# A change to a kernel

A Trainium2 kernel in Tile for eight cores. Each change is traced through the code before it is run; then its result is given, and at the end why.

## The inputs

From the reference program:

~~~python
D_MODEL = 1024
BATCH = 1
SEQ = 128
DEPTH = 2
DEC_BATCH = 1
DEC_SEQ = 512
PAST_LEN = 128
GRID_W = 64
N_MIXERS = 2
N_ATTN_LAYERS = (DEPTH + N_MIXERS - 1) // N_MIXERS
N_POOL_LAYERS = DEPTH // N_MIXERS
N_HEADS = 8
N_KV_HEADS = 2
HEAD_DIM = 128
GROUP = N_HEADS // N_KV_HEADS
QKV_DIM = (N_HEADS + 2 * N_KV_HEADS) * HEAD_DIM
ROPE_AXIS_DIM = HEAD_DIM // 2
ROPE_THETA = 10000.0
Q_BLOCK = 128
POOL_WINDOWS = (2, 4, 8, 16)
N_POOL_GROUPS = 4
POOL_GROUP_DIM = D_MODEL // N_POOL_GROUPS
PEER_HEADS = 8
PEER_N_KEYS = 128
PEER_N_EXPERTS = PEER_N_KEYS * PEER_N_KEYS
PEER_TOPK = 16
PEER_QUERY_DIM = 256
PEER_HALF = PEER_QUERY_DIM // 2
PEER_BLOCK = 128
EPS = 1e-6
kernel_name = "hybrid_dit_gqa_pool_peer_step"
_drawn_inputs = setup_float32
def setup_float32(seed: int = 0) -> dict:
    key = jax.random.key(0)
    ks = jax.random.split(key, 24)
    f32 = jnp.float32
    nrm = lambda k, shp: jax.random.normal(k, shp, f32)
    return {
        "x_prompt": nrm(ks[0], (BATCH, SEQ, D_MODEL)),
        "x_sample": nrm(ks[1], (DEC_BATCH, DEC_SEQ, D_MODEL)),
        "cache_k": nrm(ks[2], (DEC_BATCH, N_ATTN_LAYERS, PAST_LEN, N_KV_HEADS, HEAD_DIM)),
        "cache_v": nrm(ks[3], (DEC_BATCH, N_ATTN_LAYERS, PAST_LEN, N_KV_HEADS, HEAD_DIM)),
        "c": nrm(ks[4], (DEC_BATCH, D_MODEL)),
        "c_ctx": nrm(ks[5], (D_MODEL,)),
        "ada_w": nrm(ks[6], (DEPTH, D_MODEL, 6 * D_MODEL)) * (0.5 * D_MODEL ** -0.5),
        "ada_b": nrm(ks[7], (DEPTH, 6 * D_MODEL)) * 0.02,
        "norm_mix_g": 1.0 + 0.1 * nrm(ks[8], (DEPTH, D_MODEL)),
        "norm_ffn_g": 1.0 + 0.1 * nrm(ks[9], (DEPTH, D_MODEL)),
        "final_norm_g": 1.0 + 0.1 * nrm(ks[10], (D_MODEL,)),
        "attn_w_qkv": nrm(ks[11], (N_ATTN_LAYERS, D_MODEL, QKV_DIM)) * D_MODEL ** -0.5,
        "attn_q_norm_g": 1.0 + 0.1 * nrm(ks[12], (N_ATTN_LAYERS, HEAD_DIM)),
        "attn_k_norm_g": 1.0 + 0.1 * nrm(ks[13], (N_ATTN_LAYERS, HEAD_DIM)),
        "attn_w_o": nrm(ks[14], (N_ATTN_LAYERS, N_HEADS * HEAD_DIM, D_MODEL)) * (N_HEADS * HEAD_DIM) ** -0.5,
        "pool_w": nrm(ks[15], (N_POOL_LAYERS, N_POOL_GROUPS, POOL_GROUP_DIM, POOL_GROUP_DIM)) * POOL_GROUP_DIM ** -0.5,
        "pool_scale": 1.0 + 0.1 * nrm(ks[16], (N_POOL_LAYERS, D_MODEL)),
        "peer_wq": nrm(ks[17], (DEPTH, D_MODEL, PEER_HEADS * PEER_QUERY_DIM)) * D_MODEL ** -0.5,
        "peer_keys": nrm(ks[18], (DEPTH, PEER_HEADS, 2, PEER_N_KEYS, PEER_HALF)) * PEER_HALF ** -0.5,
        "peer_u": nrm(ks[19], (DEPTH, PEER_N_EXPERTS, D_MODEL)) * D_MODEL ** -0.5,
        "peer_v": nrm(ks[20], (DEPTH, PEER_N_EXPERTS, D_MODEL)),
    }
def setup_float32(seed=0):
    import zlib
    import numpy as np
    out = dict(_drawn_inputs(seed))
    spreads = {}
    factors = {'attn_q_norm_g': 2.679}
    for name, (base, spread) in spreads.items():
        noise = np.random.default_rng([zlib.crc32(name.encode()), seed]).standard_normal(out[name].shape)
        drawn = base * np.exp(spread * noise) if base else spread * noise
        out[name] = __import__('jax').numpy.asarray(drawn.astype(out[name].dtype))
    for name, factor in factors.items():
        out[name] = (out[name] * factor).astype(out[name].dtype)
    return out
def setup_inputs():
    return {k: jnp.asarray(v).astype(jnp.bfloat16) for k, v in setup_float32(0).items()}
~~~

## The kernel

This version passes the check below. Parts that the changes do not touch are left out, as marked.

~~~python
import numpy as np
import concourse.bass as bass
from concourse import mybir
from concourse.masks import make_identity
F32 = mybir.dt.float32
BF16 = mybir.dt.bfloat16
I32 = mybir.dt.int32
ACT = mybir.ActivationFunctionType
ALU = mybir.AluOpType
AX = mybir.AxisListType
GROUPS = [list(range(8))]
P = 128
D = 1024
DC = 8
NT = 640
TOK = 80
HT = TOK // 2
NPR = 16
EPS = 1e-6
RECTS = ((0, 1, 16), (1, 1, 8), (2, 2, 5), (4, 4, 3), (8, 8, 1))
NCAND = sum(na * nb for _, na, nb in RECTS)
# ... lines 22 to 38 left out
def rope_tables():
    n, half = 512, 32
    rows = n // 64
    row = np.repeat(np.arange(rows), 64).astype(np.float32)
# ... lines 43 to 49 left out
def pool_tables():
    out = np.zeros((8, 128, 3, 4, TOK), np.float32)
    for r in range(8):
        mine = own_tokens(r)
        index = {t: i for i, t in enumerate(mine)}
        edge = {}
        for o in range(8):
            if o == r:
                continue
            theirs = own_tokens(o)
            for i in range(16):
                edge[theirs[i]] = (1, o * 16 + i)
                edge[theirs[16 + i]] = (2, o * 16 + i)
        for c, (s, t) in enumerate(mine):
            n = 128 if s == 0 else 512
            for w, win in enumerate(WINDOWS):
                lo, hi = max(t - win // 2, 0), min(t + win // 2, n)
                for u in range(lo, hi):
                    if (s, u) in index:
                        out[r, index[(s, u)], 0, w, c] += 1.0 / (hi - lo)
                    else:
                        k, p = edge[(s, u)]
                        out[r, p, k, w, c] += 1.0 / (hi - lo)
                out[r, c, 0, w, c] -= 1.0
    return out
def kernel(tc, ins, outs):
    nc = tc.nc
    pid = nc.partition_id()
    kvh = pid // 4
    from contextlib import ExitStack
    with ExitStack() as es:
        cst = es.enter_context(tc.sbuf_pool(name="cst", bufs=1))
        wts = es.enter_context(tc.sbuf_pool(name="wts", bufs=1))
# ... lines 83 to 85 left out
        def bankpair():
            return psA.tile([P, 2, 512], F32, tag="A", name="pA")
# ... lines 88 to 90 left out
        def evac(out, in_):
            evac_turn[0] ^= 1
            if evac_turn[0]:
                nc.scalar.copy(out, in_)
            else:
                nc.vector.tensor_copy(out, in_)
        ident = cst.tile([P, P], BF16, name="ident")
        make_identity(nc, ident[:])
# ... lines 99 to 107 stand in the diff
        nc.vector.tensor_copy(iota_a[:], iota_i[:, 0:16].unsqueeze(2).to_broadcast([P, 16, 16]))
        iota_t = cst.tile([P, P, 8], BF16, name="iota_t")
        nc.vector.tensor_copy(iota_t[:], iota_i[:].unsqueeze(2).to_broadcast([P, P, 8]))
        code = cst.tile([P, NCAND], I32, name="code")
        at = 0
        for a0, na, nb in RECTS:
            nc.gpsimd.iota(
                code[:, at : at + na * nb].rearrange("p (a b) -> p a b", b=nb),
                pattern=[[16, na], [1, nb]], base=a0 * 16, channel_multiplier=0,
            )
            at += na * nb
# ... lines 119 to 212 stand in the diff
        nc.vector.tensor_copy(vec[:], pt[:, 0:P])
        sil = cst.tile([P, 2, DC], F32, name="sil")
        nc.scalar.activation(sil[:].rearrange("p a c -> p (a c)"), vec[:, 0:16], ACT.Silu)
        s4 = cst.tile([P, DC, 4], BF16, name="s4")
        silT = sil[:].rearrange("p a c -> p c a")
        nc.vector.tensor_copy(s4[:, :, 0:2], silT)
        nc.vector.tensor_tensor(s4[:, :, 2:4], silT, s4[:, :, 0:2], ALU.subtract)
        m_all = []
        def modulation_own(layer, aw):
            pm = bank()
            pmv = pm[:, 0:24].rearrange("p (b c) -> p b c", c=4)
            for b in range(6):
                for c in range(DC):
                    nc.tensor.matmul(pmv[:, b, :], aw[:, c, b * P : b * P + P], s4[:, c, :], start=c == 0, stop=c == DC - 1)
            ml = cst.tile([P, 6, 2], F32, name=f"ml{layer}")
            mb = cst.tile([P, 6, 2], F32, name=f"mb{layer}")
            nc.vector.tensor_tensor(
                mb[:], pmv[:, :, 0:2],
                vec[:, voff["ab"] + 6 * layer : voff["ab"] + 6 * layer + 6].unsqueeze(2).to_broadcast([P, 6, 2]), ALU.add)
            nc.vector.tensor_tensor(ml[:], pmv[:, :, 2:4], mb[:], ALU.add)
            return ml
        def modulation_gather(layer, ml):
            ma = cst.tile([P, 8, 12], F32, name=f"ma{layer}")
            with tc.collective(replica_groups=GROUPS, shared_outs=[ma[:]], sems=1) as cc:
                cc.remote_dma_broadcast_einops(ma[:], ml[:].rearrange("p b c -> p (b c)"), remote_sem=cc.sems[0], repeat="R p f -> S p R f")
                cc.wait_inc(cc.sems[0], 16, acquire=[ma[:]])
            m_all.append(ma[:].rearrange("p r (b c) -> p (r b) c", c=2))
        def mod(layer, k):
            return m_all[layer][:, k * DC : k * DC + DC, :]
        def expand(dst, src):
            nc.gpsimd.tensor_copy(dst[:, :, 0:NPR], src[:, :, 1:2].to_broadcast([P, DC, NPR]))
            nc.gpsimd.tensor_copy(dst[:, :, NPR:TOK], src[:, :, 0:1].to_broadcast([P, DC, TOK - NPR]))
        def scaled(layer, k, gkey, name):
            t = res.tile([P, DC, 2], F32, name=name)
            g = vec[:, voff[gkey] + DC * layer : voff[gkey] + DC * layer + DC].unsqueeze(2).to_broadcast([P, DC, 2])
            nc.gpsimd.tensor_scalar(t[:], mod(layer, k), 1.0, None, ALU.add)
            nc.gpsimd.tensor_tensor(t[:], t[:], g, ALU.mult)
            return t
        modulation_gather(0, modulation_own(0, adaw0))
# ... lines 252 to 262 stand in the diff
        for c in range(DC):
            pb = bank(BF16)
            for i in range(5):
                nc.tensor.transpose(pb[:, i * P : i * P + P], xt[:, i, c * P : c * P + P], ident[:])
            evac(hT[:, c, :], pb[:, 0:NT])
        x0 = att.tile([P, DC, TOK], F32, name="x0")
        pb = bank(BF16)
        for c in range(DC):
            nc.tensor.transpose(pb[:, c * TOK : c * TOK + TOK], xo[:, c * P : c * P + P], ident[0:TOK, 0:TOK])
# ... lines 272 to 277 stand in the diff
        SC = float(P) ** -0.5
        nc.vector.tensor_scalar(gq[:, 0, :], gqb[:, 0, :], SC, None, ALU.mult)
        nc.vector.tensor_copy(gq[:, 1, :], gqb[:, 1, :])
        ssq = att.tile([P, 5, 2], F32, name="ssq")
        sk1 = att.tile([P, 1], F32, name="sk1")
        qraw = att.tile([P, 5, 2, P], F32, name="qraw")
        vall = att.tile([P, 5, P], BF16, name="vall")
        nk = att.tile([P, 2, P], BF16, name="nk")
        nv = att.tile([P, 2, P], BF16, name="nv")
        k1raw = att.tile([P, P], F32, name="k1raw")
        for i in range(5):
            pa = bankpair()
            for c in range(DC):
                nc.tensor.matmul(pa[:, 0, 0:384], hT[:, c, i * P : i * P + P], wq_sb[:, c, 0:384], start=c == 0, stop=c == DC - 1)
# ... lines 292 to 308 stand in the diff
                dst = qb[:, 0, j, :] if i == 0 else qraw[:, i, j, :]
                nc.vector.scalar_tensor_tensor(dst, qraw[:, i, j, :], ssq[:, i, j : j + 1], gq[:, j, :], ALU.mult, ALU.mult)
        nc.vector.scalar_tensor_tensor(nk[:, 1, :], k1raw[:], sk1[:], gq[:, 1, :], ALU.mult, ALU.mult)
        nc.gpsimd.tensor_copy(nk[:, 0, :], qb[:, 0, 1, :])
        nc.gpsimd.tensor_copy(nv[:, 0, :], vall[:, 0, :])
        nc.sync.dma_start(outs[2].rearrange("a b t h d -> (a b t) h d"), nk[:])
        nc.sync.dma_start(outs[3].rearrange("a b t h d -> (a b t) h d"), nv[:])
        t1 = att.tile([P, 4, 2, P], F32, name="t1")
        t2 = att.tile([P, 4, 2, P], F32, name="t2")
        for j in range(2):
            nc.gpsimd.tensor_tensor(t1[:, :, j, :], qraw[:, 1:5, j, :], rope[:, 0, :, :], ALU.mult)
            for s in range(2):
                src = qraw[:, 1:5, j, :].rearrange("p i (b s f) -> p i b s f", b=2, s=2)[:, :, :, 1 - s, :]
                dst = t2[:, :, j, :].rearrange("p i (b s f) -> p i b s f", b=2, s=2)[:, :, :, s, :]
# ... lines 323 to 328 left out
        pb = bank(BF16)
# ... lines 330 to 332 left out
        pb = bank(BF16)
# ... lines 334 to 345 left out
        for i in range(5):
            pa = bankpair()
            pr = att.tile([P, NT], BF16, name="pr", bufs=2)
# ... lines 349 to 369 left out
        pa = bankpair()
        nc.tensor.matmul(pa[:, 1, 0:P], vall[:, 0, :], pTp[:], start=True, stop=True)
        for c in range(5):
            nc.tensor.matmul(pa[:, 0, :], cv[:] if c == 0 else vall[:, c, :], pTs[:, c, :, :], start=c == 0, stop=c == 4)
        nc.vector.tensor_copy(oS[:, :, 0:16], pa[:, 1, 0:P].rearrange("p (s t) -> p s t", s=8))
        po = pa[:, 0, :].rearrange("p (s t) -> p s t", s=8)
        nc.scalar.copy(oS[:, :, 16:24], po[:, :, 0:8])
        nc.scalar.copy(oS[:, :, 24:32], po[:, :, 56:64])
        nc.vector.tensor_copy(oS[:, :, 32:80], po[:, :, 8:56])
        oR = att.tile([P, 8, TOK], BF16, name="oR")
# ... lines 380 to 389 stand in the diff
        for h in range(2):
            pm = bank()
            pmv = pm[:, 0 : 4 * TOK].rearrange("p (c t) -> p c t", t=TOK)
            for c in range(4):
                for r in range(8):
                    nc.tensor.matmul(pmv[:, c, :], w_o[:, r, (4 * h + c) * P : (4 * h + c) * P + P], oR[:, r, :], start=r == 0, stop=r == 7)
            sl = slice(4 * h, 4 * h + 4)
            nc.vector.tensor_tensor(xcur[:, sl, :], pmv, g1[:, sl, :], ALU.mult)
            nc.vector.tensor_tensor(xcur[:, sl, :], xcur[:, sl, :], x0[:, sl, :], ALU.add)
# ... lines 399 to 421 stand in the diff
            expand(t, src)
            return t
        def peer(layer, x):
# ... lines 425 to 445 stand in the diff
                nc.tensor.transpose(pb[:, p * P : p * P + P], keys_l[layer][:, p, :], ident[:])
            nc.scalar.copy(keysT[:].rearrange("p a n -> p (a n)"), pb[:, 0 : 2 * P])
            scr = pe.tile([P, 2, 2, 2, NT], BF16, name="scr", tag="gr0")
            qs = scr[:, 0]
            sp = scr[:, 1].rearrange("p a b t -> p (a b t)").bitcast(I32).rearrange("p (q i n) -> p q i n", q=2, i=5)
            scr2 = pe.tile([P, 2, 10, 16, 16], BF16, name="scr2", tag="gr1")
            iabx, eq = scr2[:, 0], scr2[:, 1]
            pq = [bankpair(), bankpair()]
# ... lines 454 to 465 left out
            for p in range(2):
                pa = bankpair()
# ... lines 468 to 471 left out
                for i0, n in ((0, 4), (4, 1)):
                    src = pa[:, i0 // 4, 0 : n * P].bitcast(I32).rearrange("p (i n) -> p i n", i=n)
                    nc.vector.scalar_tensor_tensor(
                        sp[:, p, i0 : i0 + n, :], src, -128,
                        iota_i[:].unsqueeze(1).to_broadcast([P, n, P]), ALU.bitwise_and, ALU.bitwise_or)
            acts = [pe.tile([P, 16, 8, HT], BF16, name="act", tag=f"act{h2}") for h2 in range(2)]
            def u_chunk(e):
                pa = bankpair()
                for c in range(DC):
                    for h2 in range(2):
                        nc.tensor.matmul(
# ... lines 483 to 501 stand in the diff
            at = 0
            for a0, na, nb in RECTS:
                o = c54[:, :, at : at + na * nb].rearrange("p i (a b) -> p i a b", b=nb)
                nc.vector.tensor_tensor(
                    o, v16[:, 0, :, a0 : a0 + na].unsqueeze(3).to_broadcast([P, 5, na, nb]),
                    v16[:, 1, :, 0:nb].unsqueeze(2).to_broadcast([P, 5, na, nb]), ALU.add)
                at += na * nb
# ... lines 509 to 524 stand in the diff
            nc.vector.tensor_scalar(ab[:, 0], wi, 4, 15, ALU.logical_shift_right, ALU.bitwise_and)
            nc.vector.tensor_scalar(ab[:, 1], wi, 15, None, ALU.bitwise_and)
            abb = sm.tile([P, 10, 16], BF16, name="abb", tag="abb")
            nc.vector.tensor_copy(abb[:], ab[:].rearrange("p q i k -> p (q i) k"))
            nc.vector.tensor_tensor(
                eq, abb[:].unsqueeze(2).to_broadcast([P, 10, 16, 16]),
                iota_a[:].unsqueeze(1).to_broadcast([P, 10, 16, 16]), ALU.is_equal)
            nc.vector.tensor_tensor(eq, eq, iabx, ALU.mult)
# ... lines 533 to 539 left out
            pb = bank(BF16)
# ... lines 541 to 545 left out
            with tc.collective(replica_groups=GROUPS, shared_outs=[ixg[:]], sems=1) as cc:
                inc = cc.remote_dma_broadcast_einops(
                    ixg[:], cT[:], remote_sem=cc.sems[0], rearrange="R (q k) (S t) -> S (R k) q t", sizes={"q": 3, "k": 16, "S": 8, "t": TOK})
                cc.wait_inc(cc.sems[0], inc, acquire=[ixg[:]])
            gr, gsds = [], []
            def g_batch(h2, t0):
                if t0 == 0:
                    gsds.append(pe.tile([P, P, HT], BF16, name="gsd", tag=f"gsd{h2}"))
                oh = sm.tile([P, 2, P, 8], BF16, name="oh", tag="oh", bufs=2)
                tt = h2 * HT + t0
                sel = lambda q: ixg[:, q, tt : tt + 8].unsqueeze(1).to_broadcast([P, P, 8])
                nc.vector.tensor_tensor(oh[:, 0], iota_t[:], sel(0), ALU.is_equal)
                nc.vector.tensor_tensor(oh[:, 1], iota_t[:], sel(1), ALU.is_equal)
                nc.vector.tensor_tensor(oh[:, 0], oh[:, 0], sel(2), ALU.mult)
                for b in range(2):
# ... lines 561 to 567 stand in the diff
                    inc = cc.remote_dma_broadcast_einops(
                        g[:].rearrange("p r i t -> p r (i t)"), gsds[h2][:].rearrange("p (s i) t -> p s (i t)", s=8),
                        remote_sem=cc.sems[0], rearrange="R p S f -> S p R f")
                    cc.wait_inc(cc.sems[0], inc, acquire=[g[:]])
                gr.append(g)
# ... lines 573 to 630 stand in the diff
                nc.tensor.matmul(pa[0:TOK, j // 2, (j % 2) * 256 : (j % 2) * 256 + 256], hb[:, 2 * j + k, :], pw[:, j, k, :], start=k == 0, stop=k == 1)
# ... lines 632 to 644 stand in the diff
            pmv = pm[:, 0 : 4 * TOK].rearrange("p (c t) -> p c t", t=TOK)
            for c4 in range(4):
                c = 4 * hf_ + c4
                w = c // 2
                nc.tensor.matmul(pmv[:, c4, :], y[:, c * P : c * P + P], mp[0:TOK, 0, w, :], start=True, stop=False)
                nc.tensor.matmul(pmv[:, c4, :], yp[:, c * P : c * P + P], mp[:, 1, w, :], start=False, stop=False)
                nc.tensor.matmul(pmv[:, c4, :], ys[:, c * P : c * P + P], mp[:, 2, w, :], start=False, stop=True)
# ... lines 652 to 659 stand in the diff
        yb = sm.tile([P, DC, TOK], BF16, name="yb", tag="sq")
        nc.vector.tensor_tensor(yb[:], yf[:], vec[:, voff["fg"] : voff["fg"] + DC].unsqueeze(2).to_broadcast([P, DC, TOK]), ALU.mult)
        pb = bank(BF16)
        for c in range(DC):
            nc.tensor.transpose(pb[0:TOK, c * P : c * P + P], yb[:, c, :], ident[:])
        yt = sm.tile([TOK, D], BF16, name="yt", tag="se")
        nc.vector.tensor_copy(yt[:], pb[0:TOK, :])
        ya = pe.tile([TOK, 8, D], BF16, name="ya", tag="act")
        with tc.collective(replica_groups=GROUPS, shared_outs=[ya[:]], sems=1) as cc:
            inc = cc.remote_dma_broadcast_einops(ya[:], yt[:], remote_sem=cc.sems[0], repeat="R t d -> S t R d")
            cc.wait_inc(cc.sems[0], inc, acquire=[ya[:]])
# ... lines 671 to 676 left out
~~~

## The check

Each version is built for the chip and then run in the instruction-level simulator with its race detector on. The run must end, and the outputs must be finite and agree with the reference within bounds. A version can fail by a data race, a semaphore race, a deadlock, NaN or inf, wrong values, a read of memory that it has not written, or a refusal by the build. The simulator fills memory that was never written with NaN and refuses most reads of bytes that still belong to an earlier tile. Tile gives a tile its slot at its first write; tiles of one tag take their slots in the order in which the code first writes them, while other ready work may be reordered; a deadlock over slots is found when the kernel is built.

## Change 1, to the kernel above

~~~diff
--- before.py
+++ after.py
@@ -99,9 +99,20 @@
         identf = cst.tile([P, P], F32, name="identf")
         make_identity(nc, identf[:])
         ones = cst.tile([P, P], BF16, name="ones")
-        nc.vector.memset(ones[:], 1.0)
+        nc.vector.memset(ones[:], 1.0 / D)
         eps_t = cst.tile([P, 1], F32, name="eps_t")
         nc.vector.memset(eps_t[:], EPS)
+        warm = cst.tile([P, 1], F32, name="warm")
+        def rsqrt_eps(out, in_):
+            nc.scalar.activation(out, in_, ACT.Sqrt, bias=eps_t[:])
+            nc.vector.reciprocal(out, out)
+        def load_table(func):
+            nc.scalar.activation(warm[:], eps_t[:], func)
+        def after(dma, inst):
+            tc.add_manual_dep(
+                dma.ins, inst.ins.name, mybir.DependencyInfo(mybir.DependencyClass.Sync, mybir.DependencyReason.DATA),
+                reason="bulk load behind the exchange")
+            return dma
         iota_i = cst.tile([P, P], I32, name="iota_i")
         nc.gpsimd.iota(iota_i[:], pattern=[[1, P]], base=0, channel_multiplier=0)
         iota_a = cst.tile([P, 16, 16], BF16, name="iota_a")
@@ -119,94 +130,92 @@
         rows = cst.tile([P, P], BF16, name="rows")
         nc.vector.memset(rows[:], 0.0)
         r8 = lambda ap: ap.flatten().rearrange("(r f) -> r f", f=P)
-        at = 0
         voff = {}
-        for key, ap in (
-            ("c", ins["c"][:, :]), ("ctx", ins["c_ctx"][:]), ("ab", ins["ada_b"][:, :]),
-            ("nm", ins["norm_mix_g"][:, :]), ("nf", ins["norm_ffn_g"][:, :]),
-            ("fg", ins["final_norm_g"][:]), ("ps", ins["pool_scale"][:, :]),
-        ):
+        nrow = [0]
+        def row(eng, key, ap):
             v = r8(ap)
             n = v.shape[0]
-            nc.sync.dma_start(rows[at : at + n, :], v)
-            voff[key] = at
-            at += n
-        nrow = at
+            eng.dma_start(rows[nrow[0] : nrow[0] + n, :], v)
+            voff[key] = nrow[0]
+            nrow[0] += n
         ap_ = es.enter_context(ExitStack())
         att = ap_.enter_context(tc.sbuf_pool(name="attn", bufs=1))
-        def load_ada(layer):
-            t = att.tile([P, DC, 768], BF16, name=f"adaw{layer}")
-            for h in range(2):
-                nc.sync.dma_start(
-                    t[:, 4 * h : 4 * h + 4, :],
-                    ins["ada_w"][layer, 512 * h : 512 * h + 512, :].rearrange("(c p) n -> p c n", p=P),
-                )
-            return t
-        adaw0 = load_ada(0)
+        def ada_tile(layer):
+            return att.tile([P, DC, 768], BF16, name=f"adaw{layer}", tag="adaw")
+        def load_ada(layer, t, h):
+            return nc.sync.dma_start(
+                t[:, 4 * h : 4 * h + 4, :],
+                ins["ada_w"][layer, 512 * h : 512 * h + 512, :].rearrange("(c p) n -> p c n", p=P))
         xt = att.tile([P, 5, D], BF16, name="xt")
+        adaw0 = ada_tile(0)
+        row(nc.sync, "c", ins["c"][:, :])
+        row(nc.scalar, "ctx", ins["c_ctx"][:])
+        load_ada(0, adaw0, 0)
         nc.scalar.dma_start(xt[:, 0, :], ins["x_prompt"][0, :, :])
+        row(nc.sync, "ab", ins["ada_b"][:, :])
+        row(nc.sync, "nm", ins["norm_mix_g"][:, :])
+        load_ada(0, adaw0, 1)
         nc.scalar.dma_start(xt[:, 1:5, :], ins["x_sample"][0].rearrange("(i p) d -> p i d", p=P))
+        row(nc.gpsimd, "nf", ins["norm_ffn_g"][:, :])
+        row(nc.gpsimd, "fg", ins["final_norm_g"][:])
+        row(nc.gpsimd, "ps", ins["pool_scale"][:, :])
         wq_sb = att.tile([P, DC, 640], BF16, name="wqkv")
         wsrc = ins["attn_w_qkv"][0].rearrange("(c p) n -> p c n", p=P)
         nc.sync.dma_start(wq_sb[:, :, 0:128], wsrc[:, :, bass.ds(pid * 128, 128)])
         nc.sync.dma_start(wq_sb[:, :, 128:256], wsrc[:, :, bass.ds(kvh * 128 + 1024, 128)])
         nc.sync.dma_start(wq_sb[:, :, 256:384], wsrc[:, :, bass.ds(kvh * 128 + 1280, 128)])
-        nc.sync.dma_start(wq_sb[:, :, 384:512], wsrc[:, :, 1152:1280])
-        nc.sync.dma_start(wq_sb[:, :, 512:640], wsrc[:, :, 1408:1536])
         xo = att.tile([TOK, D], BF16, name="xo")
-        nc.scalar.dma_start(xo[0:16, :], ins["x_prompt"][0, bass.ds(pid * 16, 16), :])
-        nc.scalar.dma_start(xo[16:24, :], ins["x_sample"][0, bass.ds(pid * 64, 8), :])
-        nc.scalar.dma_start(xo[24:32, :], ins["x_sample"][0, bass.ds(pid * 64 + 56, 8), :])
-        nc.scalar.dma_start(xo[32:80, :], ins["x_sample"][0, bass.ds(pid * 64 + 8, 48), :])
         ck = att.tile([P, P], BF16, name="ck")
         cv = att.tile([P, P], BF16, name="cv")
-        nc.scalar.dma_start(ck[:], ins["cache_k"][0, 0].rearrange("t h d -> t (h d)")[:, bass.ds(kvh * 128, 128)])
-        nc.scalar.dma_start(cv[:], ins["cache_v"][0, 0].rearrange("t h d -> t (h d)")[:, bass.ds(kvh * 128, 128)])
         gq = att.tile([P, 2, P], F32, name="gq")
         gqb = att.tile([P, 2, P], BF16, name="gqb")
-        nc.scalar.dma_start(gqb[:, 0, :], ins["attn_q_norm_g"][0:1, :].to_broadcast([P, P]))
-        nc.scalar.dma_start(gqb[:, 1, :], ins["attn_k_norm_g"][0:1, :].to_broadcast([P, P]))
         rope_d = nc.inline_tensor(rope_tables().reshape(128, 1024), name="ropetab")
         rope = att.tile([P, 2, 4, P], F32, name="rope")
-        nc.scalar.dma_start(rope[:].rearrange("p a b c -> p (a b c)"), rope_d[:, :])
-        pool_d = nc.inline_tensor(pool_tables().reshape(8 * 128, 3 * 4 * TOK), name="pooltab")
-        mpf = att.tile([P, 3 * 4 * TOK], F32, name="mpf")
-        nc.scalar.dma_start(mpf[:], pool_d[bass.ds(pid * 128, 128), :])
+        pool_d = nc.inline_tensor(pool_tables().reshape(8 * 128, 3 * 4 * TOK).astype(mybir.dt.np(BF16)), name="pooltab")
         mp = cst.tile([P, 3, 4, TOK], BF16, name="mp")
-        nc.gpsimd.tensor_copy(mp[:].rearrange("p a b c -> p (a b c)"), mpf[:])
         w_o = att.tile([P, 8, D], BF16, name="w_o")
-        nc.sync.dma_start(w_o[:], ins["attn_w_o"][0].rearrange("(r p) n -> p r n", p=P))
+        def late_loads(ready):
+            sy, sc = nc.sync, nc.scalar
+            out = [
+                sc.dma_start(gqb[:, 0, :], ins["attn_q_norm_g"][0:1, :].to_broadcast([P, P])),
+                sc.dma_start(gqb[:, 1, :], ins["attn_k_norm_g"][0:1, :].to_broadcast([P, P])),
+                sy.dma_start(wq_sb[:, :, 384:512], wsrc[:, :, 1152:1280]),
+                sy.dma_start(wq_sb[:, :, 512:640], wsrc[:, :, 1408:1536]),
+                sc.dma_start(rope[:].rearrange("p a b c -> p (a b c)"), rope_d[:, :]),
+                sc.dma_start(ck[:], ins["cache_k"][0, 0].rearrange("t h d -> t (h d)")[:, bass.ds(kvh * 128, 128)]),
+                sc.dma_start(cv[:], ins["cache_v"][0, 0].rearrange("t h d -> t (h d)")[:, bass.ds(kvh * 128, 128)]),
+                sy.dma_start(xo[0:16, :], ins["x_prompt"][0, bass.ds(pid * 16, 16), :]),
+                sy.dma_start(xo[16:24, :], ins["x_sample"][0, bass.ds(pid * 64, 8), :]),
+                sy.dma_start(xo[24:32, :], ins["x_sample"][0, bass.ds(pid * 64 + 56, 8), :]),
+                sy.dma_start(xo[32:80, :], ins["x_sample"][0, bass.ds(pid * 64 + 8, 48), :]),
+            ]
+            for d in out:
+                after(d, ready)
         wq_l, keys_l, u_l, v_l, u_t = {}, {}, {}, {}, {}
-        def load_q(layer):
+        def load_q(layer, behind):
             t = wts.tile([P, DC, 256], BF16, name="wqp", tag="wqp", bufs=1)
-            nc.sync.dma_start(t[:], ins["peer_wq"][layer].rearrange("(c p) n -> p c n", p=P))
+            after(nc.sync.dma_start(t[:], ins["peer_wq"][layer].rearrange("(c p) n -> p c n", p=P)), behind)
             k = wts.tile([P, 2, P], BF16, name="keys", tag="keys", bufs=1)
-            nc.sync.dma_start(k[:], ins["peer_keys"][layer, 0].rearrange("a n c -> n a c"))
+            after(nc.sync.dma_start(k[:], ins["peer_keys"][layer, 0].rearrange("a n c -> n a c")), behind)
             wq_l[layer], keys_l[layer] = t, k
-        def load_u(layer):
-            us = []
-            for e in range(8):
-                t = wts.tile([P, 2, D], BF16, name="un", tag="un", bufs=2)
-                nc.sync.dma_start(t[:], ins["peer_u"][layer, 256 * e : 256 * e + 256, :].rearrange("(i p) d -> p i d", p=P))
-                us.append(t)
-            u_l[layer] = us
-        def load_v(layer):
-            vs = []
-            for e in range(8):
-                t = pe.tile([P, 2, D], BF16, name="vn", tag="vn", bufs=8)
-                nc.sync.dma_start(t[:], ins["peer_v"][layer, 256 * e : 256 * e + 256, :].rearrange("(i p) d -> p i d", p=P))
-                vs.append(t)
-            v_l[layer] = vs
-        def transpose_u(layer):
-            uts = []
-            for e in range(16):
+        def load_u(layer, e, t, behind):
+            after(nc.sync.dma_start(t, ins["peer_u"][layer, 256 * e : 256 * e + 256, :].rearrange("(i p) d -> p i d", p=P)), behind)
+            u_l.setdefault(layer, {})[e] = t
+        def load_v(layer, e, behind):
+            t = pe.tile([P, 2, D], BF16, name="vn", tag="vn", bufs=8)
+            after(nc.sync.dma_start(t[:], ins["peer_v"][layer, 256 * e : 256 * e + 256, :].rearrange("(i p) d -> p i d", p=P)), behind)
+            v_l.setdefault(layer, []).append(t)
+        def transpose_u(layer, es_):
+            for e in es_:
                 pb = bank(BF16)
                 for c in range(DC):
                     nc.tensor.transpose(pb[:, c * P : c * P + P], u_l[layer][e // 2][:, e % 2, c * P : c * P + P], ident[:])
                 ut = wts.tile([P, DC, P], BF16, name="ut", tag="ut", bufs=16)
-                evac(ut[:].rearrange("p c e -> p (c e)"), pb[:])
-                uts.append(ut)
-            u_t[layer] = uts
+                if e % 5 in (1, 3):
+                    nc.scalar.copy(ut[:].rearrange("p c e -> p (c e)"), pb[:])
+                else:
+                    nc.vector.tensor_copy(ut[:].rearrange("p c e -> p (c e)"), pb[:])
+                u_t.setdefault(layer, []).append(ut)
         pt = bank(BF16)
         nc.tensor.transpose(pt[:, 0:P], rows[:], ident[:])
         vec = cst.tile([P, P], F32, name="vec")
@@ -252,11 +261,9 @@
         ss = att.tile([P, 5], F32, name="ss")
         junk = att.tile([P, D], BF16, name="junk", bufs=2)
         for i in range(5):
-            nc.scalar.activation(junk[:], xt[:, i, :], ACT.Square, accum_out=ss[:, i : i + 1])
-        std = att.tile([P, 5], F32, name="std")
-        nc.scalar.activation(std[:], ss[:], ACT.Sqrt, bias=eps_t[:], scale=1.0 / D)
+            nc.scalar.activation(junk[:], xt[:, i, :], ACT.Square, scale=float(D) ** -0.5, accum_out=ss[:, i : i + 1])
         rstd = att.tile([P, 5], F32, name="rstd")
-        nc.vector.reciprocal(rstd[:], std[:])
+        rsqrt_eps(rstd[:], ss[:])
         for i in range(5):
             nc.vector.tensor_scalar(xt[:, i, :], xt[:, i, :], rstd[:, i : i + 1], None, ALU.mult)
         hT = att.tile([P, DC, NT], BF16, name="hT")
@@ -272,6 +279,18 @@
         nc.vector.tensor_copy(x0[:].rearrange("p c t -> p (c t)"), pb[:, 0 : DC * TOK])
         sA = scaled(0, 1, "nm", "sA0")
         sh = mod(0, 0)
+        got = nc.vector.tensor_copy(gq[:, 0, 0:2], sA[:, 0, :])
+        late_loads(got)
+        for e in range(8):
+            t = att.tile([P, 2, D], BF16, name="un0", tag="un0", bufs=6)
+            load_u(0, e, t[:], got)
+        transpose_u(0, range(16))
+        after(nc.sync.dma_start(w_o[:], ins["attn_w_o"][0].rearrange("(r p) n -> p r n", p=P)), got)
+        after(nc.sync.dma_start(mp[:].rearrange("p a b c -> p (a b c)"), pool_d[bass.ds(pid * 128, 128), :]), got)
+        load_q(0, got)
+        adaw1 = ada_tile(1)
+        for h in range(2):
+            after(load_ada(1, adaw1, h), got)
         for c in range(DC):
             for lo, hi, k in ((0, 128, 1), (128, 640, 0)):
                 nc.vector.tensor_scalar(hT[:, c, lo:hi], hT[:, c, lo:hi], sA[:, c, k : k + 1], sh[:, c, k : k + 1], ALU.mult, ALU.add)
@@ -292,17 +311,15 @@
             if i == 0:
                 for c in range(DC):
                     nc.tensor.matmul(pa[:, 1, 0:256], hT[:, c, 0:P], wq_sb[:, c, 384:640], start=c == 0, stop=c == DC - 1)
-                nc.scalar.activation(junk[:, 0:P], pa[:, 1, 0:P], ACT.Square, accum_out=sk1[:])
+                nc.scalar.activation(junk[:, 0:P], pa[:, 1, 0:P], ACT.Square, scale=float(P) ** -0.5, accum_out=sk1[:])
                 nc.vector.tensor_copy(k1raw[:], pa[:, 1, 0:P])
                 nc.vector.tensor_copy(nv[:, 1, :], pa[:, 1, P : 2 * P])
             for j in range(2):
-                nc.scalar.activation(junk[:, 0:P], pa[:, 0, j * P : j * P + P], ACT.Square, accum_out=ssq[:, i, j : j + 1])
+                nc.scalar.activation(junk[:, 0:P], pa[:, 0, j * P : j * P + P], ACT.Square, scale=float(P) ** -0.5, accum_out=ssq[:, i, j : j + 1])
             nc.vector.tensor_copy(qraw[:, i, :, :], pa[:, 0, 0:256].rearrange("p (a b) -> p a b", a=2))
             nc.scalar.copy(vall[:, i, :], pa[:, 0, 256:384])
-        nc.scalar.activation(ssq[:], ssq[:], ACT.Sqrt, bias=eps_t[:], scale=1.0 / P)
-        nc.scalar.activation(sk1[:], sk1[:], ACT.Sqrt, bias=eps_t[:], scale=1.0 / P)
-        nc.vector.reciprocal(ssq[:], ssq[:])
-        nc.vector.reciprocal(sk1[:], sk1[:])
+        rsqrt_eps(ssq[:], ssq[:])
+        rsqrt_eps(sk1[:], sk1[:])
         qb = att.tile([P, 5, 2, P], BF16, name="qb")
         for i in range(5):
             for j in range(2):
@@ -380,10 +397,7 @@
         with tc.collective(replica_groups=GROUPS, shared_outs=[oR[:]], sems=1) as cc:
             inc = cc.remote_dma_broadcast_einops(oR[:], oS[:], remote_sem=cc.sems[0], rearrange="R p S f -> S p R f")
             cc.wait_inc(cc.sems[0], inc, acquire=[oR[:]])
-        load_q(0)
-        load_u(0)
-        transpose_u(0)
-        ml1 = modulation_own(1, load_ada(1))
+        ml1 = modulation_own(1, adaw1)
         xcur = res.tile([P, DC, TOK], F32, name="x1", tag="x", bufs=2)
         g1 = att.tile([P, DC, TOK], F32, name="g1e")
         expand(g1, mod(0, 2))
@@ -399,23 +413,23 @@
         ap_.close()
         pe = es.enter_context(tc.sbuf_pool(name="peer", bufs=1, reuse_waits="tile"))
         sm = es.enter_context(tc.sbuf_pool(name="small", bufs=1, reuse_waits="tile"))
-        load_v(0)
         def rms(x):
+            load_table(ACT.Sqrt)
             sq = sm.tile([P, DC, TOK], BF16, name="sq", tag="sq")
-            nc.scalar.activation(sq[:], x[:], ACT.Square)
             pm = bank()
+            for c0 in range(0, DC, 4):
+                nc.scalar.activation(sq[:, c0 : c0 + 4], x[:, c0 : c0 + 4], ACT.Square)
             for c in range(DC):
                 nc.tensor.matmul(pm[:, 0:TOK], ones[:], sq[:, c, :], start=c == 0, stop=c == DC - 1)
             r = sm.tile([P, TOK], F32, name="rr", tag="rr")
-            nc.scalar.activation(r[:], pm[:, 0:TOK], ACT.Sqrt, bias=eps_t[:], scale=1.0 / D)
-            nc.vector.reciprocal(r[:], r[:])
+            rsqrt_eps(r[:], pm[:, 0:TOK])
             return r
-        def modulated(x, se, she, name):
+        def modulated(x, se, she, hi, name):
+            h = sm.tile([P, DC, TOK], F32, name=name, tag="hmod")
+            nc.vector.tensor_tensor(h[:], x[:], se[:], ALU.mult)
             r = rms(x)
-            h = sm.tile([P, DC, TOK], F32, name=name, tag="hmod")
-            nc.vector.tensor_tensor(h[:], x[:], r[:].unsqueeze(1).to_broadcast([P, DC, TOK]), ALU.mult)
-            nc.vector.tensor_tensor(h[:], h[:], se[:], ALU.mult)
-            nc.vector.tensor_tensor(h[:], h[:], she[:], ALU.add)
+            nc.vector.tensor_tensor(h[:], h[:], r[:].unsqueeze(1).to_broadcast([P, DC, TOK]), ALU.mult)
+            nc.vector.tensor_tensor(hi, h[:], she[:], ALU.add)
             return h
         def expanded(src, tag):
             t = sm.tile([P, DC, TOK], F32, name=tag, tag=tag, bufs=1)
@@ -425,21 +439,23 @@
             se = expanded(scaled(layer, 4, "nf", f"sF{layer}"), "se")
             she = expanded(mod(layer, 3), "she")
             g2 = expanded(mod(layer, 5), "g2e")
-            h = modulated(x, se, she, "hF")
-            hs = sm.tile([P, 2, DC * TOK], BF16, name="hs", tag="hs")
-            hf = h[:].rearrange("p c t -> p (c t)")
-            nc.vector.tensor_copy(hs[:, 0, :], hf)
-            nc.vector.tensor_tensor(hs[:, 1, :], hf, hs[:, 0, :], ALU.subtract)
+            hs = sm.tile([P, 2, DC, TOK], BF16, name="hs", tag="hs")
+            h = modulated(x, se, she, hs[:, 0], "hF")
+            nc.gpsimd.tensor_tensor(h[:], h[:], she[:], ALU.add)
+            nc.vector.tensor_tensor(hs[:, 1], h[:], hs[:, 0], ALU.subtract)
             hh = pe.tile([P, 8, DC, TOK], BF16, name="hh", tag="hh")
             hl = pe.tile([P, 8, DC, TOK], BF16, name="hl", tag="gsd0")
             with tc.collective(replica_groups=GROUPS, shared_outs=[hh[:], hl[:]], sems=2) as cc:
                 for k, dst in enumerate((hh, hl)):
                     inc = cc.remote_dma_broadcast_einops(
-                        dst[:].rearrange("p r c t -> p r (c t)"), hs[:, k, :], remote_sem=cc.sems[k], repeat="R p f -> S p R f")
+                        dst[:].rearrange("p r c t -> p r (c t)"), hs[:, k].rearrange("p c t -> p (c t)"), remote_sem=cc.sems[k], repeat="R p f -> S p R f")
                 for k, dst in enumerate((hh, hl)):
                     cc.wait_inc(cc.sems[k], inc, acquire=[dst[:]])
             if layer == 0:
                 modulation_gather(1, ml1)
+            load_table(ACT.Gelu)
+            if layer == 1:
+                transpose_u(1, range(11, 16))
             keysT = sm.tile([P, 2, P], BF16, name="keysT", tag="keysT")
             pb = bank(BF16)
             for p in range(2):
@@ -483,19 +499,23 @@
                             pa[:, h2, 0:320], u_t[layer][e][:, c, :], hh[:, :, c, h2 * HT : h2 * HT + HT],
                             start=c == 0, stop=c == DC - 1)
                 for h2 in range(2):
-                    nc.scalar.activation(acts[h2][:, e].rearrange("p r t -> p (r t)"), pa[:, h2, 0:320], ACT.Gelu)
-            for e in range(5):
+                    done = nc.scalar.activation(acts[h2][:, e].rearrange("p r t -> p (r t)"), pa[:, h2, 0:320], ACT.Gelu)
+                if e < 8:
+                    load_v(layer, e, done)
+            for e in range(6):
                 u_chunk(e)
             v16 = sm.tile([P, 2, 5, 16], F32, name="v16", tag="v16")
             c54 = sm.tile([P, 5, NCAND], F32, name="c54", tag="c54")
             w16 = sm.tile([P, 5, 16], F32, name="w16", tag="w16")
-            tmp = sm.tile([P, P], F32, name="tmp", tag="tmp", bufs=2)
+            def top16(out, scores):
+                for o, v in zip(out, scores):
+                    nc.vector.max(o[:, 0:8], v)
+                for o, v in zip(out, scores):
+                    nc.vector.match_replace(v, o[:, 0:8], v, -3.0e38)
+                for o, v in zip(out, scores):
+                    nc.vector.max(o[:, 8:16], v)
             for p in range(2):
-                for i in range(5):
-                    s = sp[:, p, i, :].bitcast(F32)
-                    nc.vector.max(v16[:, p, i, 0:8], s)
-                    nc.vector.match_replace(tmp[:], v16[:, p, i, 0:8], s, -3.0e38)
-                    nc.vector.max(v16[:, p, i, 8:16], tmp[:])
+                top16([v16[:, p, i, :] for i in range(5)], [sp[:, p, i, :].bitcast(F32) for i in range(5)])
             iab = sm.tile([P, 2, 5, 16], I32, name="iab", tag="iab")
             nc.vector.tensor_scalar(iab[:], v16[:].bitcast(I32), 127, None, ALU.bitwise_and)
             nc.scalar.copy(iabx, iab[:].rearrange("p q i a -> p (q i) a").unsqueeze(3).to_broadcast([P, 10, 16, 16]))
@@ -509,16 +529,13 @@
             ci = c54[:].bitcast(I32)
             nc.vector.scalar_tensor_tensor(
                 ci, ci, -256, code[:].unsqueeze(1).to_broadcast([P, 5, NCAND]), ALU.bitwise_and, ALU.bitwise_or)
-            for i in range(5):
-                nc.vector.max(w16[:, i, 0:8], c54[:, i, :])
-                nc.vector.match_replace(tmp[:, 0:NCAND], w16[:, i, 0:8], c54[:, i, :], -3.0e38)
-                nc.vector.max(w16[:, i, 8:16], tmp[:, 0:NCAND])
+            top16([w16[:, i, :] for i in range(5)], [c54[:, i, :] for i in range(5)])
             comb = sm.tile([P, 5, 3, 16], BF16, name="comb", tag="comb")
             ge = sm.tile([P, 5, 16], F32, name="ge", tag="ge")
             gs = sm.tile([P, 5], F32, name="gs", tag="gs")
             nc.vector.tensor_tensor(ge[:], w16[:], w16[:, :, 0:1].to_broadcast([P, 5, 16]), ALU.subtract)
             nc.scalar.activation(ge[:], ge[:], ACT.Exp)
-            for e in range(5, 8):
+            for e in range(6, 7):
                 u_chunk(e)
             wi = w16[:].bitcast(I32)
             ab = sm.tile([P, 2, 5, 16], I32, name="ab", tag="ab")
@@ -561,7 +578,7 @@
                     pb = bank()
                     for u in range(4):
                         nc.tensor.matmul(pb[:, u * P : u * P + P], oh[:, 1, :, 4 * b + u], oh[:, 0, :, 4 * b + u], start=True, stop=True)
-                    evac(gsds[h2][:, :, t0 + 4 * b : t0 + 4 * b + 4], pb[:].rearrange("p (u i) -> p i u", u=4))
+                    nc.scalar.copy(gsds[h2][:, :, t0 + 4 * b : t0 + 4 * b + 4], pb[:].rearrange("p (u i) -> p i u", u=4))
             def g_send(h2):
                 g = pe.tile([P, 8, 16, HT], BF16, name="gr", tag=f"gr{h2}")
                 with tc.collective(replica_groups=GROUPS, shared_outs=[g[:]], sems=1) as cc:
@@ -573,58 +590,75 @@
             def gate(h2):
                 for e in range(16):
                     nc.vector.tensor_tensor(acts[h2][:, e], acts[h2][:, e], gr[h2][:, :, e, :], ALU.mult)
-            for e in range(8, 11):
-                u_chunk(e)
-            for k in range(5):
-                u_chunk(11 + k)
-                g_batch(0, 8 * k)
-            g_send(0)
-            for k in range(5):
-                g_batch(1, 8 * k)
-            g_send(1)
+            plan = [7, 8, (0, 0), 9, (0, 8), (0, 16), 10, (0, 24), (0, 32), 11, (1, 0), (1, 8), 12, (1, 16), (1, 24), 13, (1, 32), 14, 15]
+            for step in plan:
+                if isinstance(step, int):
+                    u_chunk(step)
+                else:
+                    g_batch(*step)
+                    if step[1] == 32:
+                        g_send(step[0])
             gate(0)
             gate(1)
             pr = sm.tile([P, DC, TOK], F32, name="pr", tag="hmod")
-            for h2 in range(2):
-                for c0 in range(0, DC, 2):
-                    pa = bankpair()
-                    for c in range(2):
-                        for e in range(16):
-                            nc.tensor.matmul(
-                                pa[:, c, 0:320], v_l[layer][e // 2][:, e % 2, (c0 + c) * P : (c0 + c) * P + P],
-                                acts[h2][:, e].rearrange("p r t -> p (r t)"), start=e == 0, stop=e == 15)
-                    ps_ = sm.tile([P, 8, 2, HT], BF16, name="ps_", tag=("se", "she")[c0 // 2 % 2])
-                    nc.scalar.copy(ps_[:].rearrange("p s c t -> p c s t"), pa[:, :, 0:320].rearrange("p c (s t) -> p c s t", s=8))
-                    rv = sm.tile([P, 8, 2, HT], BF16, name="rv", tag=("hs", "sq")[c0 // 2 % 2])
-                    with tc.collective(replica_groups=GROUPS, shared_outs=[rv[:]], sems=1) as cc:
-                        inc = cc.remote_dma_broadcast_einops(
-                            rv[:].rearrange("p r c t -> p r (c t)"), ps_[:].rearrange("p s c t -> p s (c t)"),
-                            remote_sem=cc.sems[0], rearrange="R p S f -> S p R f")
-                        cc.wait_inc(cc.sems[0], inc, acquire=[rv[:]])
-                    nc.vector.tensor_reduce(
-                        pr[:, c0 : c0 + 2, h2 * HT : h2 * HT + HT], rv[:].rearrange("p r c t -> p c t r"), AX.X, ALU.add)
             xn = res.tile([P, DC, TOK], F32, name=f"xp{layer}", tag="x", bufs=2)
-            nc.vector.tensor_tensor(xn[:], pr[:], g2[:], ALU.mult)
-            nc.vector.tensor_tensor(xn[:], xn[:], x[:], ALU.add)
+            pieces = [(h2, c0) for h2 in range(2) for c0 in range(0, DC, 2)]
+            rvs = []
+            def reduce_piece(k):
+                h2, c0 = pieces[k]
+                sl = (slice(None), slice(c0, c0 + 2), slice(h2 * HT, h2 * HT + HT))
+                nc.vector.tensor_reduce(pr[sl], rvs[k][:].rearrange("p r c t -> p c t r"), AX.X, ALU.add)
+                nc.vector.tensor_tensor(xn[sl], pr[sl], g2[sl], ALU.mult)
+                nc.vector.tensor_tensor(xn[sl], xn[sl], x[sl], ALU.add)
+            for k, (h2, c0) in enumerate(pieces):
+                pa = bankpair()
+                for c in range(2):
+                    for e in range(16):
+                        nc.tensor.matmul(
+                            pa[:, c, 0:320], v_l[layer][e // 2][:, e % 2, (c0 + c) * P : (c0 + c) * P + P],
+                            acts[h2][:, e].rearrange("p r t -> p (r t)"), start=e == 0, stop=e == 15)
+                ps_ = sm.tile([P, 8, 2, HT], BF16, name="ps_", tag=("se", "she")[k % 2])
+                done = nc.scalar.copy(ps_[:].rearrange("p s c t -> p c s t"), pa[:, :, 0:320].rearrange("p c (s t) -> p c s t", s=8))
+                rv = sm.tile([P, 8, 2, HT], BF16, name="rv", tag=("hs", "sq")[k % 2])
+                with tc.collective(replica_groups=GROUPS, shared_outs=[rv[:]], sems=1) as cc:
+                    inc = cc.remote_dma_broadcast_einops(
+                        rv[:].rearrange("p r c t -> p r (c t)"), ps_[:].rearrange("p s c t -> p s (c t)"),
+                        remote_sem=cc.sems[0], rearrange="R p S f -> S p R f")
+                    cc.wait_inc(cc.sems[0], inc, acquire=[rv[:]])
+                rvs.append(rv)
+                if layer == 0 and k < 7:
+                    prefetch(k, done)
+                if k:
+                    reduce_piece(k - 1)
+            if layer == 0:
+                transpose_u(1, range(0, 5))
+            reduce_piece(7)
             return xn
+        pf = {}
+        def prefetch(k, behind):
+            if k == 0:
+                pf["pw"] = pe.tile([P, 4, 2, 256], BF16, name="pw", tag="gr0")
+                for j in range(4):
+                    after(nc.sync.dma_start(pf["pw"][:, j, :, :], ins["pool_w"][0, j].rearrange("(k p) n -> p k n", p=P)), behind)
+                for e in (6, 7):
+                    load_u(1, e, wts.tile([P, 2, D], BF16, name="un", tag="un", bufs=2)[:], behind)
+            else:
+                if k in (1, 3, 5):
+                    pf["u"] = pe.tile([P, 2, 2, D], BF16, name="un1", tag={1: "hh", 3: "gsd0", 5: "gsd1"}[k])
+                load_u(1, k - 1, pf["u"][:, 1 - k % 2], behind)
+                if k == 6:
+                    load_q(1, behind)
         MAN = {mybir.EngineType.PE, mybir.EngineType.Activation, mybir.EngineType.DVE}
-        with tc.manual_schedule(engines=MAN):
-            xcur = peer(0, xcur)
-        load_q(1)
-        load_u(1)
-        transpose_u(1)
-        load_v(1)
-        pw = pe.tile([P, 4, 2, 256], BF16, name="pw", tag="gr0")
-        for j in range(4):
-            nc.sync.dma_start(pw[:, j, :, :], ins["pool_w"][0, j].rearrange("(k p) n -> p k n", p=P))
+        ms = es.enter_context(tc.manual_schedule(engines=MAN))
+        xcur = peer(0, xcur)
+        pw = pf["pw"]
         se = expanded(scaled(1, 1, "nm", "sM1"), "se")
         she = expanded(mod(1, 0), "she")
         gp = res.tile([P, DC, 2], F32, name="gp")
         nc.gpsimd.tensor_tensor(gp[:], mod(1, 2), vec[:, voff["ps"] : voff["ps"] + DC].unsqueeze(2).to_broadcast([P, DC, 2]), ALU.mult)
         g1p = expanded(gp, "g2e")
-        h = modulated(xcur, se, she, "hP")
         hb = sm.tile([P, DC, TOK], BF16, name="hb", tag="hs")
-        nc.vector.tensor_copy(hb[:], h[:])
+        modulated(xcur, se, she, hb[:], "hP")
         pa = bankpair()
         for j in range(4):
             for k in range(2):
@@ -632,13 +666,14 @@
         y = sm.tile([TOK, D], BF16, name="y", tag="hmod")
         nc.scalar.copy(y[:, 0:512], pa[0:TOK, 0, :])
         nc.vector.tensor_copy(y[:, 512:1024], pa[0:TOK, 1, :])
-        yp = pe.tile([P, D], BF16, name="yp", tag="gsd0")
-        ys = pe.tile([P, D], BF16, name="ys", tag="gsd1")
+        yp = pe.tile([P, D], BF16, name="yp", tag="gr1")
+        ys = sm.tile([P, D], BF16, name="ys", tag="oh", bufs=2)
         with tc.collective(replica_groups=GROUPS, shared_outs=[yp[:], ys[:]], sems=2) as cc:
             for k, dst in enumerate((yp, ys)):
                 inc = cc.remote_dma_broadcast_einops(dst[:], y[16 * k : 16 * k + 16, :], remote_sem=cc.sems[k], repeat="R t d -> S (R t) d")
             for k, dst in enumerate((yp, ys)):
                 cc.wait_inc(cc.sems[k], inc, acquire=[dst[:]])
+        transpose_u(1, range(5, 11))
         xn = res.tile([P, DC, TOK], F32, name="x3", tag="x", bufs=2)
         for hf_ in range(2):
             pm = bank()
@@ -652,8 +687,7 @@
             sl = slice(4 * hf_, 4 * hf_ + 4)
             nc.vector.tensor_tensor(xn[:, sl, :], pmv, g1p[:, sl, :], ALU.mult)
             nc.vector.tensor_tensor(xn[:, sl, :], xn[:, sl, :], xcur[:, sl, :], ALU.add)
-        with tc.manual_schedule(engines=MAN):
-            xcur = peer(1, xn)
+        xcur = peer(1, xn)
         r = rms(xcur)
         yf = sm.tile([P, DC, TOK], F32, name="yf", tag="hmod")
         nc.vector.tensor_tensor(yf[:], xcur[:], r[:].unsqueeze(1).to_broadcast([P, DC, TOK]), ALU.mult)
~~~

### Trace

1. Hunks in order.
- 99: `ones` becomes 1/D; adds `warm`, `rsqrt_eps`, `load_table`, `after`.
- 119: row loads go through `row` on three queues. `adaw0`/`adaw1` share tag "adaw". `mpf` goes. `gqb`, half of `wq_sb`, `rope`, `ck`, `cv`, `xo` loads move into the function `late_loads(ready)`. `load_q`, `load_u`, `load_v`, `transpose_u` take new arguments.
- 252: mean square by `scale=D**-0.5`, `std` removed.
- 272: `got`, the call `late_loads(got)`, eight `un0` tiles in 6 slots, `transpose_u(0, range(16))`, `w_o`, `mp`, `load_q(0)`, `adaw1`.
- 292: q/k norms rescaled.
- 380: loads removed here, `modulation_own(1, adaw1)`.
- 399, 425: `rms`, `modulated` with output `hi`, `hs` shape, table loads, `transpose_u(1, range(11, 16))`.
- 483, 509: `load_v` inside `u_chunk`, `top16` in place, chunk split 6/1.
- 561, 573: `plan`, pieces with delayed reduction, `prefetch` into tags gr0, hh, gsd0, gsd1, un.
- 632, 652: `yp` in gr1, `ys` in tag oh, `transpose_u(1, range(5, 11))`, one manual schedule.

2. Norm arithmetic. Does the scaling still give sqrt(mean + eps)? `Square` with `scale=float(D) ** -0.5` accumulates x²/D, and `rsqrt_eps` uses `bias=eps_t[:]` with no scale. The Trainium skill's ScalarE page has out = func(scale*in + bias), so the sum is the mean. In `rms` the matmul with `ones` = 2^-10, exact in bf16, gives the mean in PSUM; ScalarE may read PSUM and writes SBUF. The printed use of `ones` is `rms` alone; omitted lines cannot be judged.

3. Row offsets. `vec[:, 0:16]` feeds `sil`, so c must be at 0 and ctx at 8. `row` is called c, ctx, ab, nm, nf, fg, ps, the old order; `nrow[0]` advances at trace time, whatever the queue. With the per-core 12 rows of ab that `6 * layer` implies, nm starts at 28 and the total is 76, within 128. `rows` is memset first and all rows are written before the `pt` transpose in the text. This closes.

4. Moved loads: who writes each tile before its first read? `late_loads` is only a definition in hunk 119. Its single call is in hunk 272, after `sh = mod(0, 0)`.
- `gqb`: read by `nc.vector.tensor_scalar(gq[:, 0, :], gqb[:, 0, :], SC, ...)`, which follows the hunk. Closed.
- `wq_sb[:, :, 384:640]`: read in the loop `pa[:, 1, 0:256]`, i == 0, after the call. Columns 0:384 are still loaded early. Closed.
- `rope`: read in `t1`, after. `cv`: read at `cv[:] if c == 0`, after. `ck` is read in unprinted lines, which lie after the call if they belong to the score part.
- `xo`: read by `nc.tensor.transpose(pb[:, c * TOK : c * TOK + TOK], xo[:, c * P : c * P + P], ident[0:TOK, 0:TOK])`. Counting from line 263 (`for c in range(DC)` after the 252 to 262 gap): 264 `pb`, 265, 266 transpose, 267 `evac`, 268 `x0`, 269 `pb`, 270 `for c`, 271 this transpose. The hunk starts at 272 with the copy to `x0`. So the read of `xo` is traced before the call.

5. Does anything else write `xo` before line 271? The four old writes, `nc.scalar.dma_start(xo[0:16, :], ...)` through `xo[32:80, :]`, are deleted from the early block. The only new ones are the `sy.dma_start(xo[...])` inside `late_loads`. Hunk 252 changes only `ss`, `std`, `rstd`; its visible lines hold no call. Therefore the eight transposes, c = 0 with columns 0:128, c = 4 with 512:640, c = 7 with 896:1024, all 80 partitions, read a tile with no earlier write in the text.

6. Could Tile turn the read into one after the DMA? Dependencies are tracked from the access history as instructions are traced. At line 271 there is no writer to depend on, so there is no RAW edge. When the DMAs are traced, the earlier transposes are readers, giving a WAR edge: the DMA waits for the transpose. Moreover each DMA is put behind `got`, which needs `sA`, hence the modulation exchange. The order is read first, write afterwards, on every schedule. The read gets bytes that are unwritten as `xo`, NaN or another tile's, and they flow by `nc.vector.tensor_copy(x0[...], pb[...])` into `xcur + x0`, the residual stream.

7. Slots in hunk 272. Do eight `un0` in 6 slots block? Loads 6 and 7 wait for the slots of 0 and 1, released after the transposes of e = 0..3, which depend only on loads 0 and 1. `ut` has 16 slots for 16 tiles. `adaw1` waits for `modulation_own(0, adaw0)`, traced earlier, and `got` is downstream of that already. No cycle appears.

8. `got` writes `gq[:, 0, 0:2]`, later overwritten by the `tensor_scalar` on all of `gq[:, 0, :]`; same engine, and Tile tracks WAW. Harmless.

9. `modulated`: x*se, then *r, then `hi` = h + she; Pool adds she into `h` in place after that read, and `hs[:, 1]` = h − hi. Same sums as before. `top16` replaces in place; `sp` and `c54` have no later printed reader.

10. Chunks: 0..5, 6, then plan 7..15, each once; batches (0,0..32), (1,0..32) with a send at 32. `load_v` for e = 0..7 gives eight tiles for `v_l`, in order.

11. `prefetch` trips: k = 0 loads `pw` and u 6, 7; k = 1 and 2 put u 0, 1 in tag hh; k = 3, 4 put u 2, 3 in gsd0; k = 5, 6 put u 4, 5 in gsd1. `1 - k % 2` is 0 for odd k and 1 for even k. `un1` takes 8192 bytes against 10240 for `hh`. Transposes 0..4, 5..10, 11..15 use chunks 0..2, 2..5, 5..7, all loaded; hh and gsd0 are free of `un1` before peer(1) writes them, and gsd1 is free after transpose 11, ahead of its `g_batch`. Closed.

12. `reduce_piece`: pieces 0..6 run one trip late, 7 at the end; `rv` slots alternate hs/sq, so piece k+2 waits for piece k, which is reduced in trip k+1. No cycle.

13. Weighing. The one certain fault is the read of `xo` at line 271 before any write: `late_loads(got)` comes eight transposes too late, and the WAR edge fixes that wrong order. It is met in the attention prologue, before everything in the peer part. NaN in `x0` would be the downstream form, and a complaint by the build over a tile without a slot is another possible form, but the cause is a read of unwritten memory. The forecast is a failure by such a read.

Verdict before the run: it reads memory that it has not written, or goes out of bounds (chance of passing: 3 in 100).

### Result

The version produced NaN or inf.

~~~text
concourse.bass_interp.WorkerFailure: Worker process crashed during simulation: 1 (exit code 1), 2 (exit code 1), 3 (exit code 1), 4 (exit code 1), 5 (exit code 1), 6 (exit code 1), 7 (exit code 1), 8 (exit code 1)
Worker 1 raised bass_rust.NonfiniteError: pB_314 has 81920 nan elements, 100%
(The other workers' errors are in this exception's `raised`, and on stderr.)
~~~

## Trying a fix

Steps 4 to 6 found this fault. Worker 1's `pB_314`, 81920 NaN at 100%, is 128 × 640, the `DC * TOK` columns of the eight `xo` transposes. The repair must trace the loads first; moving the `x0` block below `late_loads(got)` keeps them behind the exchange.

~~~diff
--- before.py
+++ after.py
@@ -273,4 +273,8 @@
                 nc.tensor.transpose(pb[:, i * P : i * P + P], xt[:, i, c * P : c * P + P], ident[:])
             evac(hT[:, c, :], pb[:, 0:NT])
+        sA = scaled(0, 1, "nm", "sA0")
+        sh = mod(0, 0)
+        got = nc.vector.tensor_copy(gq[:, 0, 0:2], sA[:, 0, :])
+        late_loads(got)
         x0 = att.tile([P, DC, TOK], F32, name="x0")
         pb = bank(BF16)
@@ -278,8 +282,4 @@
             nc.tensor.transpose(pb[:, c * TOK : c * TOK + TOK], xo[:, c * P : c * P + P], ident[0:TOK, 0:TOK])
         nc.vector.tensor_copy(x0[:].rearrange("p c t -> p (c t)"), pb[:, 0 : DC * TOK])
-        sA = scaled(0, 1, "nm", "sA0")
-        sh = mod(0, 0)
-        got = nc.vector.tensor_copy(gq[:, 0, 0:2], sA[:, 0, :])
-        late_loads(got)
         for e in range(8):
             t = att.tile([P, 2, D], BF16, name="un0", tag="un0", bufs=6)
~~~

All four `xo` loads, covering partitions 0:16, 16:24, 24:32 and 32:80, now precede the transposes, so each transpose waits for data. The first reader of `x0` stays later, and no tile is added. The moved PSUM tile waits for `got`, which needs only earlier banks, so no slot cycle appears. The other moved loads precede their printed readers. The main risk is a second fault in the long peer rewrite that the early NaN hid. Chance of passing: 77 in 100.

The patched version passed the check.

The pass bears out that `xo` was read ahead of its loads, and the patch cures that; the patched version was not run on a chip. All four loads stay behind `got`, so no part of the change is given up, but the transposes now wait for the exchange too. Tracing only those loads above the transposes, without `after`, would be another place to mend; it would give up their place behind the exchange. 81920 alone does not single out the `xo` transposes: `evac(hT[:, c, :], pb[:, 0:NT])` also reads 128 × 640. That no slot cycle appears rests partly on left-out lines, those that define `bank` and its pool.

## Why change 1 failed

Tile takes dependencies from the access history in code order, so a read is ordered only behind writes already traced. Before the change, `nc.scalar.dma_start(xo[0:16, :], ...)` and its three companions stood earlier in the text and protected these transposes.

On a chip (not run) the failing order would put leftover SBUF bytes into `x0`, and so into `xcur`, giving wrong outputs: a real harm, not only an objection of the checker.

The trace in hindsight. The forecast was right that the version fails and about the cause, but not about the class: the verdict named a read of unwritten memory, and the recorded failure is NaN. Steps 4 to 6 decided it. The read of `xo` itself was not refused; the NaN was reported in the PSUM tile, just ahead of `x0`, where step 13 placed the downstream form.

Step 1 is false in "half of `wq_sb`": the moved columns are 384:640, 256 of 640, two fifths.

Step 4 left `ck` open because its reader is not printed. The patched version's pass settles that doubt, and the one that step 2 left about `ones`, and bears out the slots, the prefetch tags and the in-place `top16`, as far as the check goes. No second fault showed.

To carry over. When loads move later in the code, for instance into a function that is called further down, check for every tile they fill that each read meant to see their data is traced after them, since Tile orders a read only behind writes already traced.
